# Attention epilogue: softmax normalisation moved from VectorE to GpSimd, with new staging buffers and semaphores

A Trainium2 kernel in raw Bass, reviewed for correctness before it was run.

## The reference

~~~python
import math
import jax, jax.numpy as jnp
from jax import lax
import numpy as np
D_MODEL = 1024
BATCH = 1
SEQ = 2048
DEPTH = 1
HEAD_DIM = 64
A_HEADS = 8
B_HEADS = 8
B_KV_HEADS = 2
IDX_HEADS = 4
IDX_DIM = 64
TOPK_MAX = 256
WINDOW = 128
BLOCK = 128
N_BUCKETS = 32
MAX_DISTANCE = 128
D_FF = 3072
CONV_W = 3
LN_EPS = 1e-5
ALPHA = (2 * DEPTH) ** 0.25
BETA = (8 * DEPTH) ** -0.25
A_Q = A_HEADS * HEAD_DIM
A_KV = HEAD_DIM
IDX_Q = IDX_HEADS * IDX_DIM
IDX_K = IDX_DIM
IDX_W = IDX_HEADS
B_Q = B_HEADS * HEAD_DIM
B_KV = B_KV_HEADS * HEAD_DIM
GATE = 2 * D_MODEL
IN_SIZES = (A_Q, A_KV, A_KV, IDX_Q, IDX_K, IDX_W, B_Q, B_KV, B_KV, GATE)
IN_VALUE_SLOTS = (2, 8)
D_IN = sum(IN_SIZES)
SPLIT_POINTS = tuple(int(c) for c in np.cumsum(IN_SIZES)[:-1])
kernel_name = "hybrid_dsa_swa_sink_gated_deepnorm"
def layer_norm(x, g, b):
    xf = x.astype(jnp.float32)
    mu = jnp.mean(xf, axis=-1, keepdims=True)
    var = jnp.mean(jnp.square(xf - mu), axis=-1, keepdims=True)
    return ((xf - mu) * lax.rsqrt(var + LN_EPS)).astype(x.dtype) * g + b
def t5_bucket(dist):
    max_exact = N_BUCKETS // 2
    d = jnp.maximum(dist, 0)
    df = jnp.maximum(d, 1).astype(jnp.float32)
    large = max_exact + (jnp.log(df / max_exact) / math.log(MAX_DISTANCE / max_exact)
                         * (N_BUCKETS - max_exact)).astype(jnp.int32)
    large = jnp.minimum(large, N_BUCKETS - 1)
    return jnp.where(d < max_exact, d, large)
def sparse_attention(q, k, v, qi, ki, wi, bias_a):
    bsz, s_len = q.shape[0], q.shape[1]
    topk = min(TOPK_MAX, s_len // 4)
    n_blk = s_len // BLOCK
    key_pos = jnp.arange(s_len, dtype=jnp.int32)
    scale = HEAD_DIM ** -0.5
    gather = jax.vmap(lambda t, idx: t[idx])
    def block(n):
        start = n * BLOCK
        qb = lax.dynamic_slice_in_dim(q, start, BLOCK, axis=1)
        qib = lax.dynamic_slice_in_dim(qi, start, BLOCK, axis=1)
        wib = lax.dynamic_slice_in_dim(wi, start, BLOCK, axis=1)
        q_pos = start + jnp.arange(BLOCK, dtype=jnp.int32)
        dots = jnp.einsum('bqhd,bkd->bqhk', qib, ki, preferred_element_type=jnp.float32)
        score = jnp.einsum('bqh,bqhk->bqk', wib.astype(jnp.float32), jax.nn.relu(dots))
        causal = key_pos[None, :] <= q_pos[:, None]
        score = jnp.where(causal[None], score, -jnp.inf)
        _, sel = lax.top_k(score, topk)
        valid = sel <= q_pos[None, :, None]
        kg = gather(k, sel)
        vg = gather(v, sel)
        logits = jnp.einsum('bqhd,bqkd->bhqk', qb, kg,
                            preferred_element_type=jnp.float32) * scale
        bias = bias_a[t5_bucket(q_pos[None, :, None] - sel)]
        logits = logits + jnp.transpose(bias, (0, 3, 1, 2)).astype(jnp.float32)
        logits = jnp.where(valid[:, None], logits, -jnp.inf)
        p = jax.nn.softmax(logits, axis=-1)
        return jnp.einsum('bhqk,bqkd->bqhd', p.astype(v.dtype), vg)
    out = lax.map(block, jnp.arange(n_blk, dtype=jnp.int32))
    return jnp.transpose(out, (1, 0, 2, 3, 4)).reshape(bsz, s_len, A_HEADS * HEAD_DIM)
def sliding_window_attention(q, k, v, sinks, bias_b):
    bsz, s_len = q.shape[0], q.shape[1]
    n_blk = s_len // BLOCK
    grp = B_HEADS // B_KV_HEADS
    scale = HEAD_DIM ** -0.5
    qb = q.reshape(bsz, n_blk, BLOCK, B_KV_HEADS, grp, HEAD_DIM)
    def band(t):
        tp = jnp.pad(t, ((0, 0), (BLOCK, 0), (0, 0), (0, 0)))
        tb = tp.reshape(bsz, n_blk + 1, BLOCK, B_KV_HEADS, HEAD_DIM)
        return jnp.concatenate([tb[:, :-1], tb[:, 1:]], axis=2)
    kb, vb = band(k), band(v)
    logits = jnp.einsum('bnqhgd,bnkhd->bnhgqk', qb, kb,
                        preferred_element_type=jnp.float32) * scale
    i = jnp.arange(BLOCK, dtype=jnp.int32)[:, None]
    j = jnp.arange(2 * BLOCK, dtype=jnp.int32)[None, :]
    dist = i + BLOCK - j
    bias = bias_b[t5_bucket(dist)]
    bias = jnp.transpose(bias, (2, 0, 1)).reshape(B_KV_HEADS, grp, BLOCK, 2 * BLOCK)
    key_pos = jnp.arange(n_blk, dtype=jnp.int32)[:, None, None] * BLOCK - BLOCK + j[None]
    mask = (dist >= 0)[None] & (dist < WINDOW)[None] & (key_pos >= 0)
    logits = jnp.where(mask[None, :, None, None], logits + bias.astype(jnp.float32), -jnp.inf)
    sink = sinks.astype(jnp.float32).reshape(B_KV_HEADS, grp)[None, None, :, :, None, None]
    m = jnp.maximum(jnp.max(logits, axis=-1, keepdims=True), sink)
    e = jnp.exp(logits - m)
    p = e / (jnp.sum(e, axis=-1, keepdims=True) + jnp.exp(sink - m))
    o = jnp.einsum('bnhgqk,bnkhd->bnqhgd', p.astype(v.dtype), vb)
    return o.reshape(bsz, s_len, B_HEADS * HEAD_DIM)
def token_mixer(x, w_in, w_pa, w_pb, w_o, sinks, rel_bias):
    bsz, s_len, _ = x.shape
    z = x @ w_in
    qa, ka, va, qi, ki, wi, qb, kb, vb, gate = jnp.split(z, SPLIT_POINTS, axis=-1)
    wi = wi * (IDX_HEADS ** -0.5 * IDX_DIM ** -0.5)
    ya = sparse_attention(qa.reshape(bsz, s_len, A_HEADS, HEAD_DIM), ka, va,
                          qi.reshape(bsz, s_len, IDX_HEADS, IDX_DIM), ki, wi,
                          rel_bias[:, :A_HEADS])
    yb = sliding_window_attention(qb.reshape(bsz, s_len, B_HEADS, HEAD_DIM),
                                  kb.reshape(bsz, s_len, B_KV_HEADS, HEAD_DIM),
                                  vb.reshape(bsz, s_len, B_KV_HEADS, HEAD_DIM),
                                  sinks, rel_bias[:, A_HEADS:])
    g = jax.nn.sigmoid(gate)
    merged = g[..., :D_MODEL] * (ya @ w_pa) + g[..., D_MODEL:] * (yb @ w_pb)
    return merged @ w_o
def conv_ffn(x, w_up, conv_w, conv_b, w_down):
    s_len = x.shape[1]
    u = x @ w_up
    up = jnp.pad(u, ((0, 0), (CONV_W - 1, 0), (0, 0)))
    c = conv_b + sum(up[:, j:j + s_len] * conv_w[j] for j in range(CONV_W))
    gte, val = c[..., :D_FF], c[..., D_FF:]
    return (jax.nn.gelu(gte) * val) @ w_down
def setup_inputs(seed: int = 0) -> dict:
    key = jax.random.key(seed)
    ks = jax.random.split(key, 16)
    f32 = jnp.float32
    nrm = lambda k, shape, s: jax.random.normal(k, shape, f32) * s
    col_scale = jnp.concatenate([
        jnp.full((n,), BETA if idx in IN_VALUE_SLOTS else 1.0, f32)
        for idx, n in enumerate(IN_SIZES)])
    return {
        "x": nrm(ks[0], (BATCH, SEQ, D_MODEL), 1.0),
        "w_in": nrm(ks[1], (DEPTH, D_MODEL, D_IN), D_MODEL ** -0.5) * col_scale,
        "w_pa": nrm(ks[2], (DEPTH, A_Q, D_MODEL), A_Q ** -0.5 * BETA),
        "w_pb": nrm(ks[3], (DEPTH, B_Q, D_MODEL), B_Q ** -0.5 * BETA),
        "w_o": nrm(ks[4], (DEPTH, D_MODEL, D_MODEL), D_MODEL ** -0.5 * BETA),
        "attn_sinks": nrm(ks[5], (DEPTH, B_HEADS), 0.5),
        "rel_bias": nrm(ks[6], (N_BUCKETS, A_HEADS + B_HEADS), 0.5),
        "ln1_g": 1.0 + nrm(ks[7], (DEPTH, D_MODEL), 0.02),
        "ln1_b": nrm(ks[8], (DEPTH, D_MODEL), 0.02),
        "w_up": nrm(ks[9], (DEPTH, D_MODEL, 2 * D_FF), D_MODEL ** -0.5 * BETA),
        "conv_w": nrm(ks[10], (DEPTH, CONV_W, 2 * D_FF), CONV_W ** -0.5),
        "conv_b": nrm(ks[11], (DEPTH, 2 * D_FF), 0.02),
        "w_down": nrm(ks[12], (DEPTH, D_FF, D_MODEL), D_FF ** -0.5 * BETA),
        "ln2_g": 1.0 + nrm(ks[13], (DEPTH, D_MODEL), 0.02),
        "ln2_b": nrm(ks[14], (DEPTH, D_MODEL), 0.02),
    }
def reference(x, w_in, w_pa, w_pb, w_o, attn_sinks, rel_bias, ln1_g, ln1_b,
              w_up, conv_w, conv_b, w_down, ln2_g, ln2_b):
    for l in range(DEPTH):
        mix = token_mixer(x, w_in[l], w_pa[l], w_pb[l], w_o[l], attn_sinks[l], rel_bias)
        x = layer_norm(ALPHA * x + mix, ln1_g[l], ln1_b[l])
        ffn = conv_ffn(x, w_up[l], conv_w[l], conv_b[l], w_down[l])
        x = layer_norm(ALPHA * x + ffn, ln2_g[l], ln2_b[l])
    return x
_drawn_inputs = setup_inputs
def setup_inputs(seed=0):
    import zlib
    import numpy as np
    out = dict(_drawn_inputs(seed))
    spreads = {}
    factors = {'w_pa': 4.281,
     'w_pb': 3.557,
     'w_o': 2.741,
     'attn_sinks': 29.528,
     'rel_bias': 7.048,
     'ln1_g': 7.754,
     'ln1_b': 8.184,
     'conv_b': 8.0,
     'ln2_g': 7.512,
     'ln2_b': 7.876}
    for name, (base, spread) in spreads.items():
        noise = np.random.default_rng([zlib.crc32(name.encode()), seed]).standard_normal(out[name].shape)
        drawn = base * np.exp(spread * noise) if base else spread * noise
        out[name] = __import__('jax').numpy.asarray(drawn.astype(out[name].dtype))
    for name, factor in factors.items():
        out[name] = (out[name] * factor).astype(out[name].dtype)
    return out
~~~

## The kernel before

This version passed the check below.

Parts that the change does not touch are left out, as marked.

~~~python
from contextlib import ExitStack
import concourse.bass as bass
from concourse import mybir
ALU = mybir.AluOpType
ACT = mybir.ActivationFunctionType
AX = mybir.AxisListType
F32 = mybir.dt.float32
F32R = mybir.dt.float32r
BF16 = mybir.dt.bfloat16
I32 = mybir.dt.int32
P = 128
SEQ, DM, DH = 2048, 1024, 64
NB = SEQ // P
KT = DM // P
HEADS = 8
QW = HEADS * P
IDX_HEADS, TOPK, WINDOW = 4, 256, 128
NBUCKET, MAXDIST = 32, 128
DFF = 3072
FT = DFF // P
ALPHA = 2.0 ** 0.25
EPS = 1e-5
SCALE = DH ** -0.5
C_QA, C_KA, C_QI, C_KI, C_WI, C_QB, C_KB, C_VB, C_G = 0, 512, 640, 896, 960, 964, 1476, 1604, 1732
D_IN = C_G + 2 * DM
NEG = -1.0e30
LOW = -3.0e38
CH = 512
NCH = SEQ // CH
BAND = 384
class Stage:
# ... lines 32 to 41 left out
    def sb(self, name, shape, dt):
        return self.ctx.enter_context(self.nc.sbuf_tensor(f"{self.name}_{name}", shape, dt))
    def ps(self, name, shape, dt=F32):
        return self.ctx.enter_context(self.nc.psum_tensor(f"{self.name}_{name}", shape, dt))
    def sem(self, name):
        self.sems.append(self.nc.alloc_semaphore(f"{self.name}_{name}"))
# ... lines 48 to 88 left out
def stage_project(nc, x, w_in, zt, xhi, xlo, ident):
    with Stage(nc, "prj") as s:
        RX = 3
# ... lines 92 to 102 left out
        G = 2 * NB
# ... lines 104 to 164 left out
def stage_index(nc, zt, score, ident):
    with Stage(nc, "idx") as s:
# ... lines 167 to 180 left out
        FIRST = TOPK // P
# ... lines 182 to 196 left out
        @block.gpsimd
        def _(pool):
            pool.memset(tri[:], 0.0).then_inc(tri0, 1)
            pool.wait_ge(tri0, 1)
            pool.affine_select(out=tri[:], in_=tri[:], pattern=[[-1, P]], compare_op=ALU.is_ge, fill=LOW,
                               base=0, channel_multiplier=1).then_inc(trid, 1)
        @block.scalar
        def _(act):
            for i in range(IDX_HEADS + 1):
                act.wait_ge(ld, 32 * (i + 1))
                act.activation(qst[:, i, :] if i < IDX_HEADS else khh[:], raw[:], ACT.Copy).then_inc(rd, 1)
            for i, (n, c, w) in enumerate(work):
                for h in range(IDX_HEADS):
# ... lines 210 to 214 left out
        def _(dve):
# ... lines 216 to 221 left out
            dve.tensor_scalar(wi[:], dots[:, 0, 0:NB * IDX_HEADS].rearrange("p (n h) -> p n h", n=NB),
                              IDX_HEADS ** -0.5 * DH ** -0.5, None, ALU.mult).then_inc(wiv, 1)
            dve.wait_ge(wiv, 1)
            dve.wait_ge(trid, 1)
            links = 0
            link = s.sem("link")
            for i, (n, c, w) in enumerate(work):
# ... lines 229 to 245 left out
                if diag:
                    dve.wait_ge(link, links)
                    dve.tensor_tensor(sc[:, i % 2, w - P:w], sc[:, i % 2, w - P:w], tri[:], ALU.add).then_inc(ac, 1)
        @block.tensor
        def _(pe):
# ... lines 251 to 264 left out
def stage_select(nc, w_in, zt, score, mask, xhi, xlo):
    with Stage(nc, "sel") as s:
# ... lines 267 to 275 left out
        GM = max(len(g) for g in groups)
        WIDE = max(sum((n + 1) * P for n in g) for g in groups)
# ... lines 278 to 328 left out
        @block.gpsimd
        def _(pool):
            for t in range(len(tiles)):
                pool.wait_ge(whid, t + 1)
                pool.tensor_tensor(wlo[:, t % 2], wraw[:, t % 2], f32(whi[:, t % 2]), ALU.subtract).then_inc(wlod, 1)
        @block.tensor
        def _(pe):
# ... lines 336 to 345 left out
        def _(dve):
# ... lines 347 to 352 left out
            for g, blocks in enumerate(groups):
# ... lines 354 to 372 left out
                STEPS = m + 5
                with dve.Fori(0, 31) as r:
# ... lines 375 to 377 left out
                    for i, n in enumerate(blocks):
# ... lines 379 to 381 left out
                        dve.tensor_scalar((gt, eq)[i % 2][:, 0:w], scs[:, off[i]:off[i] + w], cand[:, i:i + 1].bitcast(F32), 0.0,
                                          ALU.is_ge, ALU.add, accum_out=cnt[:, i:i + 1]).then_inc(dv, 1)
                    dve.wait_ge(dv, v0 + 1 + m)
                    dve.scalar_tensor_tensor(ok[:, 0:m], cnt[:, 0:m], TOPK - 0.5, neg[:, 0:m], ALU.is_ge, ALU.not_equal).then_inc(dv, 1)
                    dve.wait_ge(dv, v0 + 2 + m)
                    dve.tensor_scalar(okm[:, 0:m], ok[:, 0:m], -1.0, None, ALU.mult).then_inc(dv, 1)
                    dve.wait_ge(dv, v0 + 3 + m)
                    dve.scalar_tensor_tensor(thr[:, 0:m], okm[:, 0:m], bit[:, 0:1], thr[:, 0:m], ALU.bitwise_and, ALU.bitwise_or).then_inc(dv, 1)
                    dve.wait_ge(dv, v0 + 4 + m)
                    dve.tensor_scalar(bit[:, 0:1], bit[:, 0:1], 1, None, ALU.logical_shift_right).then_inc(dv, 1)
                    dve.wait_ge(dv, v0 + 5 + m)
                n_dv += 31 * STEPS
                v = link(dve.tensor_tensor(thr[:, 0:m], thr[:, 0:m], neg1[:, 0:m], ALU.add))
                dve.wait_ge(dv, v)
                for i, n in enumerate(blocks):
# ... lines 397 to 408 left out
                    if n_st:
                        dve.wait_ge(stm, n_st)
                    dve.tensor_scalar(msk[:, 0:w], sel[:, 0:w], -1.0, -NEG, ALU.add, ALU.mult).then_inc(mkd, 1)
                    n_st += 16
def stage_attend(nc, kind, zt, mask, bands, sinks, yt, ident):
    with Stage(nc, f"att{kind}") as s:
        KV = 1 + kind
        AHEAD = 1 + kind
        NQ = AHEAD + 1
        C_Q = C_QB if kind else C_QA
        KROW = [C_KB, C_KB + DH] if kind else [C_KA]
        VROW = C_VB if kind else C_KA
        khh = s.sb("khh", [P, KV, SEQ], F32R)
        klo = s.sb("klo", [P, KV, SEQ], F32R)
        vhi = s.sb("vhi", [P, KV, NB, P], F32R)
        vlo = s.sb("vlo", [P, KV, NB, P], F32R)
        bhi = s.sb("bhi", [P, 2, QW], F32R)
        blo = s.sb("blo", [P, 2, QW], F32R)
        bq = s.sb("bq", [P, HEADS, 2 * P], BF16)
        raw = s.sb("raw", [P, 2, QW], F32)
        qst = s.sb("qst", [P, NQ, QW], F32R)
        q2 = s.sb("q2", [P, NQ, QW], F32R)
        PS = 3 - kind
        pf = s.sb("pf", [P, PS, QW], F32)
        phi = s.sb("phi", [P, PS, QW], F32R)
        plo = s.sb("plo", [P, PS, QW], F32R)
        msk = s.sb("msk", [P, 2, SEQ], BF16)
        cm = s.sb("cm", [P, 2 * P], BF16)
        cm0 = s.sb("cm0", [P, 2 * P], BF16)
        idb = s.sb("idb", [P, P], BF16)
        idr = s.sb("idr", [P, P], F32R)
        nid = s.sb("nid", [P, P], F32)
        irep = s.sb("irep", [P, CH], BF16)
        ones = s.sb("ones", [P, P], F32R)
        dg = s.sb("dg", [P, QW], F32R)
        aux = s.sb("aux", [P, QW], F32)
        y = s.sb("y", [P, 4, P], F32)
        junk = s.sb("junk", [P, 2, CH], BF16)
        mx = s.sb("mx", [P, HEADS, NCH], F32)
        mm8 = s.sb("mm8", [P, HEADS], F32)
        snk = s.sb("snk", [P, HEADS], F32)
        sq = s.ps("sq", [P, 2, CH])
        stp = s.ps("stp", [P, 2, QW])
        ov = s.ps("ov", [P, QW])
        names = ("ld", "rnd", "kdone", "tp", "tpe", "vdone", "bdone", "c0", "cst", "snkl", "lq0", "lq1", "lm0", "lm1",
                 "qr", "qd", "sa", "sqd", "sqr", "dvl", "dgd", "nm", "q2d", "es", "std", "ex", "ph", "pl", "pv", "yd", "sty")
        S = {n: s.sem(n) for n in names}
        block = s.block()
        flat = pf[:, 0:2].rearrange("p a b -> p (a b)")
        banks = stp[:].rearrange("p a b -> p (a b)")
        keys = [list(range(max(0, n - 1) if kind else 0, n + 1)) for n in range(NB)]
        if kind:
            tops = [[(h, 0) for h in range(0, HEADS, 2)] for n in range(NB)]
        else:
            tops = [[(h, c) for h in range(HEADS) for c in range(-(-(n + 1) * P // CH))] for n in range(NB)]
        plan = []
        for n in range(AHEAD):
            plan += [("q", n, 0)] + [("top", n, x) for x in tops[n]] + [("max", n, 0)]
        order = [(n, i) for n in range(NB) for i in range(len(keys[n]))]
        plan.append(("logits", 0, 0))
        for g, (n, i) in enumerate(order):
            ahead = n + AHEAD
            if i == 0:
                todo = list(tops[ahead]) if ahead < NB else []
                per = -(-len(todo) // max(1, len(keys[n]) - 1))
                if todo:
                    plan.append(("q", ahead, 0))
            nxt = order[g + 1] if g + 1 < len(order) else None
            if nxt and nxt[0] == n:
                plan.append(("logits", *nxt))
# ... lines 479 to 498 left out
        def _(sp):
# ... lines 500 to 511 left out
            sp.wait_ge(S["bdone"], 1)
            src = bass.AP(tensor=bands.tensor, offset=(16 + 8 * kind) * P * BAND + P - 1,
                          ap=[[BAND - 1, P], [P * BAND, HEADS], [1, 2 * P]])
            sp.dma_start(flat.rearrange("p (h q) -> p h q", h=HEADS), src).then_inc(S["ld"], 16)
            sp.dma_start(snk[:], sinks.rearrange("(o h) -> o h", o=1).broadcast_to([P, HEADS])).then_inc(S["snkl"], 16)
            for n in range(NB + AHEAD):
                if n < NB:
                    if n >= 2:
                        sp.wait_ge(S["qd"], n - 1)
                    for half in range(2):
                        sp.dma_start(raw[half * DH:(half + 1) * DH, n % 2, :].rearrange("p (h q) -> p h q", h=HEADS),
                                     zt[C_Q:C_Q + HEADS * DH, n * P:(n + 1) * P].rearrange("(h d) q -> d h q", d=DH)
                                     ).then_inc(S[f"lq{n % 2}"], 16)
                    if n >= 2 and not kind:
                        sp.wait_ge(S["pv"], first_step[n - 1])
                        sp.dma_start(msk[:, n % 2, 0:(n + 1) * P], mask[n, :, 0:(n + 1) * P]).then_inc(S[f"lm{n % 2}"], 16)
                if n >= AHEAD:
                    b = n - AHEAD
                    sp.wait_ge(S["yd"], b + 1)
                    sp.dma_start(yt[kind, :, b * P:(b + 1) * P].rearrange("(a p) q -> p a q", p=P), y[:]).then_inc(S["sty"], 16)
            sp.wait_ge(S["sty"], 16 * NB)
        @block.gpsimd
        def _(pool):
            pool.memset(f32(klo[:]), 1.0).then_inc(S["c0"], 1)
            pool.memset(f32(vhi[:, :, :, DH:P]), 1.0).then_inc(S["cst"], 1)
            pool.memset(f32(vlo[:, :, :, DH:P]), 0.0).then_inc(S["cst"], 1)
            pool.memset(f32(ones[:]), 1.0).then_inc(S["cst"], 1)
            pool.memset(cm0[:], 0.0).then_inc(S["c0"], 1)
            pool.wait_ge(S["c0"], 2)
            pool.affine_select(out=cm[:], in_=cm0[:], pattern=[[-1, 2 * P]], compare_op=ALU.is_ge, fill=NEG,
                               base=P, channel_multiplier=1).then_inc(S["cst"], 1)
        @block.scalar
        def _(act):
            for i in range(KV):
                act.wait_ge(S["ld"], 32 * (i + 1))
                act.activation(khh[:, i, :], flat, ACT.Copy).then_inc(S["rnd"], 1)
            for t in range(4):
                act.wait_ge(S["tp"], t + 1)
                src = banks[:, t * CH:(t + 1) * CH].rearrange("p (n c) -> p n c", n=4)
                for g in range(KV):
                    c = g * DH if kind else DH
                    act.activation(vhi[:, g, 4 * t:4 * t + 4, 0:DH], src[:, :, c:c + DH], ACT.Copy).then_inc(S["tpe"], 1)
            act.wait_ge(S["ld"], 32 * KV + 16 + 32)
            act.activation(bhi[:].rearrange("p a b -> p (a b)"), flat, ACT.Copy).then_inc(S["rnd"], 1)
            act.wait_ge(S["ld"], 32 * KV + 16 + 32 + 16)
            act.activation(bq[:].rearrange("p a b -> p (a b)"), flat, ACT.Copy).then_inc(S["bdone"], 1)
            def queries(n):
                act.wait_ge(S[f"lq{n % 2}"], 32 * (n // 2 + 1))
                if n >= NQ:
                    act.wait_ge(S["std"], first_step[n - NQ + 1])
                act.activation(qst[:, n % NQ, :], raw[:, n % 2, :], ACT.Copy, scale=SCALE).then_inc(S["qr"], 1)
                act.activation(q2[0:DH, n % NQ, :], raw[0:DH, n % 2, :], ACT.Copy, scale=SCALE).then_inc(S["qr"], 1)
            def exponential(n, i):
                k = first_step[n] + i
                act.wait_ge(S["std"], k + 1)
                if k >= PS:
                    act.wait_ge(S["pv"], k - PS + 1)
                    act.wait_ge(S["pl"], k - PS + 1)
                act.activation(pf[:, k % PS, :], stp[:, k % 2, :], ACT.Exp).then_inc(S["ex"], 1)
                act.wait_ge(S["ex"], k + 1)
                act.activation(phi[:, k % PS, :], pf[:, k % PS, :], ACT.Copy).then_inc(S["ph"], 1)
                if kind and i == len(keys[n]) - 1:
                    act.wait_ge(S["sa"], n + 1)
                    act.activation(aux[DH:P, :], aux[DH:P, :], ACT.Exp).then_inc(S["es"], 1)
            act.wait_ge(S["bdone"], 2)
            for op, n, x in plan:
# ... lines 578 to 581 left out
                elif op == "max":
                    act.wait_ge(S["nm"], n + 1)
                    act.activation(q2[DH:P, n % NQ, :], sq[DH:P].rearrange("p a b -> p (a b)"), ACT.Copy).then_inc(S["q2d"], 1)
        @block.vector
        def _(dve):
            dve.wait_ge(S["c0"], 1)
            for i in range(KV):
                dve.wait_ge(S["rnd"], i + 1)
                dve.tensor_tensor(klo[0:DH, i, :], flat[0:DH], f32(khh[0:DH, i, :]), ALU.subtract).then_inc(S["kdone"], 1)
            for t in range(4):
                src = banks[:, t * CH:(t + 1) * CH].rearrange("p (n c) -> p n c", n=4)
                for g in range(KV):
                    c = g * DH if kind else DH
                    dve.wait_ge(S["tpe"], KV * (t + 1))
                    dve.tensor_tensor(vlo[:, g, 4 * t:4 * t + 4, 0:DH], src[:, :, c:c + DH], f32(vhi[:, g, 4 * t:4 * t + 4, 0:DH]),
                                      ALU.subtract).then_inc(S["vdone"], 1)
            dve.wait_ge(S["rnd"], KV + 1)
            dve.tensor_tensor(blo[:].rearrange("p a b -> p (a b)"), flat, f32(bhi[:].rearrange("p a b -> p (a b)")),
                              ALU.subtract).then_inc(S["bdone"], 1)
            dve.tensor_copy(idb[:], ident[:]).then_inc(S["cst"], 1)
            dve.tensor_copy(idr[:], ident[:]).then_inc(S["cst"], 1)
            dve.tensor_scalar(nid[:], ident[:], -1.0, None, ALU.mult).then_inc(S["cst"], 1)
            dve.tensor_copy(irep[:].rearrange("p (a b) -> p a b", a=4),
                            ident[:].rearrange("p (a b) -> p a b", a=1).broadcast_to([P, 4, P])).then_inc(S["cst"], 1)
            dve.wait_ge(S["cst"], 8)
            dve.wait_ge(S["snkl"], 16)
            links = 0
            def link(ins):
                nonlocal links
                links += 1
                ins.then_inc(S["dvl"], 1)
                dve.wait_ge(S["dvl"], links)
            def maxima(n, x):
                h, c = x
                k = bank[(n, x)]
                dve.wait_ge(S["sqd"], top_no[(n, x)] + 1)
                if kind:
                    w = P * min(2, n + 1)
                    dve.tensor_reduce(mm8[:, h:h + 2], sq[:, k, :].rearrange("p (a b) -> p a b", a=2)[:, :, 0:w],
                                      AX.X, ALU.max).then_inc(S["sqr"], 1)
                    return
                w = min(CH, (n + 1) * P - c * CH)
                if n >= 2:
                    dve.wait_ge(S[f"lm{n % 2}"], 16 * (n // 2))
                    m = msk[:, n % 2, c * CH:c * CH + w]
                else:
                    m = cm[:, P - n * P:2 * P]
                if top_no[(n, x)] >= 2:
                    dve.wait_ge(S["sqr"], top_no[(n, x)] - 1)
                dve.tensor_tensor_reduce(junk[:, top_no[(n, x)] % 2, 0:w], sq[:, k, 0:w], m, 1.0, 4 * NEG, ALU.add, ALU.max,
                                         mx[:, h, c:c + 1]).then_inc(S["sqr"], 1)
            def negmax(n):
                dve.wait_ge(S["sqr"], top_end[n])
                if kind:
                    link(dve.tensor_tensor(mm8[:], mm8[:], snk[:], ALU.max))
                else:
                    link(dve.tensor_reduce(mm8[:], mx[:, :, 0:-(-(n + 1) * P // CH)], AX.X, ALU.max))
                if n:
                    dve.wait_ge(S["nm"], n)
                dve.tensor_tensor(dg[:].rearrange("p (h q) -> p h q", h=HEADS),
                                  nid[:].rearrange("p (o q) -> p o q", o=1).broadcast_to([P, HEADS, P]),
                                  mm8[:].rearrange("p (h o) -> p h o", o=1).broadcast_to([P, HEADS, P]),
                                  ALU.mult).then_inc(S["dgd"], 1)
            def low_part(n, i):
                k = first_step[n] + i
                if kind and i == len(keys[n]) - 1:
                    dve.wait_ge(S["q2d"], n + 1)
                    dve.tensor_tensor(aux[DH:P].rearrange("p (h q) -> p h q", h=HEADS),
                                      f32(q2[DH:P, n % NQ, :]).rearrange("p (h q) -> p h q", h=HEADS),
                                      snk[DH:P].rearrange("p (h o) -> p h o", o=1).broadcast_to([DH, HEADS, P]),
                                      ALU.add).then_inc(S["sa"], 1)
                dve.wait_ge(S["ph"], k + 1)
                if k >= PS:
                    dve.wait_ge(S["pv"], k - PS + 1)
                dve.tensor_tensor(plo[:, k % PS, :], pf[:, k % PS, :], f32(phi[:, k % PS, :]), ALU.subtract).then_inc(S["pl"], 1)
            def finish(n):
                dve.wait_ge(S["pv"], first_step[n + 1])
                if kind:
                    dve.wait_ge(S["es"], n + 1)
                    link(dve.tensor_tensor(aux[DH:P, :], ov[DH:P, :], aux[DH:P, :], ALU.add))
                    link(dve.reciprocal(aux[0:DH, :], aux[DH:P, :]))
                else:
                    link(dve.reciprocal(aux[0:DH, :], ov[DH:P, :]))
                if n:
                    dve.wait_ge(S["sty"], 16 * n)
                o4 = ov[0:DH].rearrange("p (a e q) -> p a e q", a=4, e=2)
                r4 = aux[0:DH].rearrange("p (a e q) -> p a e q", a=4, e=2)
                link(dve.tensor_tensor(y[0:DH], o4[:, :, 0, :], r4[:, :, 0, :], ALU.mult))
                dve.tensor_tensor(y[DH:P], o4[:, :, 1, :], r4[:, :, 1, :], ALU.mult).then_inc(S["yd"], 1)
            for op, n, x in plan:
                if op == "logits" and n == 0 and x == 0:
                    low_part(0, 0)
                if op == "q":
                    dve.wait_ge(S["qr"], 2 * (n + 1))
                    dve.scalar_tensor_tensor(qst[DH:P, n % NQ, :], raw[DH:P, n % 2, :], SCALE, f32(qst[DH:P, n % NQ, :]),
                                             ALU.mult, ALU.subtract).then_inc(S["qd"], 1)
                elif op == "top":
                    maxima(n, x)
                elif op == "max":
                    negmax(n)
                elif op == "values":
                    if first_step[n] + x + 1 < len(order):
                        low_part(*order[first_step[n] + x + 1])
                    if x == len(keys[n]) - 1:
                        finish(n)
        @block.tensor
        def _(pe):
            pe.wait_ge(S["ld"], 32 * KV + 16)
            for t in range(4):
                for b in range(4):
                    n = 4 * t + b
                    last = pe.transpose(banks[:, n * P:(n + 1) * P], flat[:, n * P:(n + 1) * P], ident[:])
                last.then_inc(S["tp"], 1)
            pe.wait_ge(S["vdone"], 4 * KV)
            pe.wait_ge(S["bdone"], 2)
            pe.wait_ge(S["kdone"], KV)
            pe.wait_ge(S["cst"], 8)
            def free(key):
                for prev in before[key]:
                    if prev and prev[0] == "top":
                        pe.wait_ge(S["sqr"], top_no[prev[1:]] + 1)
                    elif prev:
                        pe.wait_ge(S["q2d"], prev[1] + 1)
            def dots(n, x):
                h, c = x
                k = bank[(n, x)]
                free((n, x))
                pe.wait_ge(S["qd"], n + 1)
                if kind:
                    lo = max(0, n - 1) * P
                    w = (n + 1) * P - lo
                    for e in range(2):
                        o = sq[:, k, 256 * e:256 * e + w]
                        pe.matmul(o, qst[0:DH, n % NQ, (h + e) * P:(h + e + 1) * P], khh[0:DH, h // 4, lo:lo + w],
                                  start=True, stop=False)
                        last = pe.matmul(o, idb[:], bq[:, h + e, 256 - w:256], start=False, stop=True)
                else:
                    lo, w = c * CH, min(CH, (n + 1) * P - c * CH)
                    a = max(lo, (n - 1) * P)
                    last = pe.matmul(sq[:, k, 0:w], qst[0:DH, n % NQ, h * P:(h + 1) * P], khh[0:DH, 0, lo:lo + w],
                                     start=True, stop=a >= lo + w)
                    if a < lo + w:
                        off = a - (n - 1) * P
                        last = pe.matmul(sq[:, k, a - lo:w], idb[:], bq[:, h, off:off + lo + w - a], start=False, stop=True)
                last.then_inc(S["sqd"], 1)
            def spread(n):
                free(n)
                pe.wait_ge(S["dgd"], n + 1)
                for g in range(2):
                    last = pe.matmul(sq[:, g, :], ones[:], dg[:, g * CH:(g + 1) * CH], start=True, stop=True)
                last.then_inc(S["nm"], 1)
            def logits(n, i):
                j = keys[n][i]
                k = first_step[n] + i
                near = n - j if n - j < 2 else None
                if k >= 2:
                    pe.wait_ge(S["ex"], k - 1)
                pe.wait_ge(S["q2d"], n + 1)
                masked = not kind and (n >= 2 or near == 0)
                for g in range(2):
                    o = stp[:, k % 2, g * CH:(g + 1) * CH]
                    ks = g * kind
                    cols = slice(g * CH, (g + 1) * CH)
                    pe.matmul(o, khh[:, ks, j * P:(j + 1) * P], qst[:, n % NQ, cols], start=True, stop=False)
                    last = pe.matmul(o, klo[0:DH + 1, ks, j * P:(j + 1) * P], q2[0:DH + 1, n % NQ, cols], start=False,
                                     stop=near is None and not masked)
                    if masked:
                        m = msk[:, n % 2, j * P:(j + 1) * P] if n >= 2 else cm[:, P:2 * P]
                        last = pe.matmul(o, m, irep[:], start=False, stop=near is None)
                    if near is not None:
                        pe.matmul(o, idr[:], bhi[:, near, cols], start=False, stop=False)
                        last = pe.matmul(o, idr[:], blo[:, near, cols], start=False, stop=True)
                last.then_inc(S["std"], 1)
            def values(n, i):
                j = keys[n][i]
                k = first_step[n] + i
                first, final = i == 0, i == len(keys[n]) - 1
                pe.wait_ge(S["ph"], k + 1)
                pe.wait_ge(S["pl"], k + 1)
                if first and n:
                    pe.wait_ge(S["yd"], n)
                for g in range(2):
                    cols = slice(g * CH, (g + 1) * CH)
                    v1, v2 = vhi[:, g * kind, j, :], vlo[:, g * kind, j, :]
                    pe.matmul(ov[:, cols], v1, phi[:, k % PS, cols], start=first, stop=False)
                    pe.matmul(ov[:, cols], v1, plo[:, k % PS, cols], start=False, stop=False)
                    last = pe.matmul(ov[:, cols], v2, phi[:, k % PS, cols], start=False, stop=final)
                last.then_inc(S["pv"], 1)
            for op, n, x in plan:
                if op == "top":
                    dots(n, x)
                elif op == "max":
                    spread(n)
                elif op == "logits":
                    logits(n, x)
                elif op == "values":
                    values(n, x)
def stage_merge(nc, x, zt, yt, w_pa, w_pb, w_o, ln_g, ln_b, x1):
    with Stage(nc, "mrg") as s:
        NQ, TQ = 4, CH
# ... lines 782 to 787 left out
        pr = s.sb("pr", [P, 2, 4, P], F32)
        ph = s.sb("ph", [P, 2, 4, P], F32R)
        pl = s.sb("pl", [P, 2, 4, P], F32R)
        gr = s.sb("gr", [P, 2, TQ], F32)
# ... lines 792 to 807 left out
        S = {n: s.sem(n) for n in names}
        block = s.block()
        @block.sync
        def _(sp):
            for i, v in enumerate((ln_g, ln_b)):
                sp.dma_start(gb[:, i, :], v.broadcast_to([P, DM])).then_inc(S["gbl"], 16)
            for q in range(NQ):
# ... lines 815 to 833 left out
                for t in range(4):
# ... lines 835 to 838 left out
                    if v:
                        sp.wait_ge(S["od"], v)
                        sp.dma_start(x1[(v - 1) * P:v * P, :], o[:]).then_inc(S["st"], 16)
            sp.wait_ge(S["od"], NB)
            sp.dma_start(x1[(NB - 1) * P:NB * P, :], o[:]).then_inc(S["st"], 16)
            sp.wait_ge(S["st"], 16 * NB)
        @block.scalar
        def _(act):
            for q in range(NQ):
# ... lines 848 to 852 left out
                for m in range(KT):
                    u = q * KT + m
                    act.wait_ge(S["pld"], 32 * (u + 1))
                    if u:
                        act.wait_ge(S["ab"], u)
                    act.activation(ph[:], pr[:], ACT.Copy).then_inc(S["pr"], 1)
                    act.wait_ge(S["gl"], 32 * (u + 1))
                    if u:
# ... lines 861 to 870 left out
        def _(dve):
            links = 0
            def link(ins):
                nonlocal links
                links += 1
                ins.then_inc(S["dvl"], 1)
                dve.wait_ge(S["dvl"], links)
            dve.memset(mhalf[:], -0.5).then_inc(S["mhd"], 1)
            dve.wait_ge(S["gbl"], 32)
            for q in range(NQ):
# ... lines 881 to 883 left out
                for m in range(KT):
                    u = q * KT + m
                    dve.wait_ge(S["pr"], u + 1)
                    dve.tensor_tensor(pl[:], pr[:], f32(ph[:]), ALU.subtract).then_inc(S["ps"], 1)
                    if q == 0:
                        dve.wait_ge(S["wr"], m + 1)
# ... lines 890 to 893 left out
                    for a in range(2):
                        dve.tensor_tensor(sg[:, a, :], pab[:, u % 2, a, :], sg[:, a, :], ALU.mult).then_inc(S["gd"], 1)
                    dve.wait_ge(S["gd"], 2 * (u + 1))
                    dve.tensor_tensor(mf[:], sg[:, 0, :], sg[:, 1, :], ALU.add).then_inc(S["md"], 1)
                    dve.wait_ge(S["mr"], u + 1)
                    dve.tensor_tensor(ml[:, m, :], mf[:], f32(mh[:, m, :]), ALU.subtract).then_inc(S["mu"], 2)
                for t in range(4):
                    v = 4 * q + t
                    dve.wait_ge(S["mo"], v + 1)
                    dve.wait_ge(S[f"xl{v % 2}"], 16 * (v // 2 + 1))
                    dve.scalar_tensor_tensor(r[:], xr[:, v % 2, :], ALPHA, mix[:, v % 2, :], ALU.mult, ALU.add).then_inc(S["rd"], 1)
                    dve.wait_ge(S["rd"], v + 1)
                    for i in range(2):
                        last = dve.bn_stats(stat[:, i, :], r[:, i * CH:(i + 1) * CH])
                    link(last)
                    link(dve.bn_aggr(mv[:], stat[:]))
                    dve.tensor_scalar(mv[:, 1:2], mv[:, 1:2], EPS, None, ALU.add).then_inc(S["ms"], 1)
                    dve.wait_ge(S["pw"], v + 1)
                    link(dve.tensor_scalar(r[:], r[:], mv[:, 0:1], rstd[:], ALU.subtract, ALU.mult))
                    link(dve.tensor_tensor(r[:], r[:], gb[:, 0, :], ALU.mult))
                    if v:
                        dve.wait_ge(S["st"], 16 * v)
                    dve.tensor_tensor(o[:], r[:], gb[:, 1, :], ALU.add).then_inc(S["od"], 1)
                    dve.wait_ge(S["od"], v + 1)
        @block.gpsimd
        def _(pool):
            pool.wait_ge(S["mhd"], 1)
            for v in range(NB):
                pool.wait_ge(S["ms"], v + 1)
                pool.tensor_tensor(rstd[:], mv[:, 1:2], mhalf[:], ALU.pow).then_inc(S["pw"], 1)
        @block.tensor
        def _(pe):
# ... lines 926 to 950 left out
def stage_ffn(nc, x1, w_up, conv_w, conv_b, w_down, ln_g, ln_b, ident, out):
    with Stage(nc, "ffn") as s:
        NH, TH = 2, SEQ // 2
        TB = TH // P
        G, R = 2, 3
        NS = FT
# ... lines 957 to 981 left out
        S = {n: s.sem(n) for n in names}
        block = s.block()
        NG = NS // G
# ... lines 985 to 1055 left out
        def _(dve):
            links = 0
            def link(ins):
                nonlocal links
                links += 1
                ins.then_inc(S["dvl"], 1)
                dve.wait_ge(S["dvl"], links)
            def add_down(j, hf):
                for b in range(TB):
                    v = j * TB + b
                    dve.wait_ge(S["dm"], v + 1)
                    dve.tensor_tensor(acc[:, b, :], dn[:, v % 2, :], acc[:, b, :], ALU.add).then_inc(S["da"], 1)
            def up_weights(k, a):
                dve.wait_ge(S["uhd"], 2 * k + a + 1)
# ... lines 1070 to 1074 left out
            for hf in range(NH):
# ... lines 1076 to 1084 left out
                for t in range(NS):
# ... lines 1086 to 1091 left out
                    for a in range(2):
# ... lines 1093 to 1101 left out
                        dve.scalar_tensor_tensor(c[:, a, :], u[:, a, 2:TH + 2], cw[:, 2, a, t:t + 1], c[:, a, :], ALU.mult,
                                                 ALU.add).then_inc(S["cv"], 1)
                    dve.wait_ge(S["ge"], k + 1)
                    dve.wait_ge(S["cv"], 2 * k + 2)
                    dve.tensor_tensor(c[:, 0, :], c[:, 0, :], c[:, 1, :], ALU.mult).then_inc(S["hm"], 1)
                    dve.wait_ge(S["hr"], k + 1)
                    dve.tensor_tensor(hl[:, k % R, :], c[:, 0, :], f32(hh[:, k % R, :]), ALU.subtract).then_inc(S["hs"], 1)
# ... lines 1109 to 1113 left out
                for b in range(TB):
# ... lines 1115 to 1119 left out
                    link(dve.bn_aggr(mv[:], stat[:]))
                    dve.tensor_scalar(mv[:, 1:2], mv[:, 1:2], EPS, None, ALU.add).then_inc(S["ms"], 1)
                    dve.wait_ge(S["pw"], v + 1)
                    link(dve.tensor_scalar(acc[:, b, :], acc[:, b, :], mv[:, 0:1], rstd[:], ALU.subtract, ALU.mult))
                    link(dve.tensor_tensor(acc[:, b, :], acc[:, b, :], gb[:, 0, :], ALU.mult))
                    dve.tensor_tensor(acc[:, b, :], acc[:, b, :], gb[:, 1, :], ALU.add).then_inc(S["od"], 1)
                    dve.wait_ge(S["od"], v + 1)
        @block.gpsimd
        def _(pool):
            pool.wait_ge(S["mhd"], 1)
            for v in range(NB):
                pool.wait_ge(S["ms"], v + 1)
                pool.tensor_tensor(rstd[:], mv[:, 1:2], mhalf[:], ALU.pow).then_inc(S["pw"], 1)
        @block.tensor
        def _(pe):
# ... lines 1135 to 1178 left out
def build(nc, x, w_in, w_pa, w_pb, w_o, attn_sinks, rel_bias, ln1_g, ln1_b, w_up, conv_w, conv_b, w_down, ln2_g, ln2_b,
          onehot, out):
    zt = nc.dram_tensor("zt", (D_IN, SEQ), F32).ap()
    score = nc.dram_tensor("score", (NB, P, SEQ), F32).ap()
    mask = nc.dram_tensor("mask", (NB, P, SEQ), BF16).ap()
    bands = nc.dram_tensor("bands", (2, 16, P, BAND), F32).ap()
    yt = nc.dram_tensor("yt", (2, HEADS * DH, SEQ), F32).ap()
    x1 = nc.dram_tensor("x1", (SEQ, DM), F32).ap()
    with nc.sbuf_tensor("ident", [P, P], F32) as ident, nc.sbuf_tensor("zero", [P, P], F32) as zero:
        with nc.semaphore("idz") as idz, nc.semaphore("idd") as idd, nc.Block() as block:
            @block.gpsimd
            def _(pool):
                pool.memset(zero[:], 0.0).then_inc(idz, 1)
                pool.wait_ge(idz, 1)
                pool.affine_select(out=ident[:], in_=zero[:], pattern=[[-1, P]], compare_op=ALU.not_equal, fill=1.0,
                                   base=0, channel_multiplier=1).then_inc(idd, 1)
                pool.wait_ge(idd, 1)
        stage_tables(nc, rel_bias, onehot, bands)
        with nc.sbuf_tensor("xhi", [P, KT, SEQ], F32R) as xhi, nc.sbuf_tensor("xlo", [P, KT, SEQ], F32R) as xlo:
# ... lines 1198 to 1222 left out
_INS = ["x", "w_in", "w_pa", "w_pb", "w_o", "attn_sinks", "rel_bias", "ln1_g", "ln1_b", "w_up", "conv_w", "conv_b",
        "w_down", "ln2_g", "ln2_b"]
def kernel(**inputs):
# ... lines 1226 to 1231 left out
    for name in _INS:
        a = _np.ascontiguousarray(inputs[name])
        arrays[f"in_{name}_dram"] = a
        args.append(nc.dram_tensor(f"in_{name}_dram", a.shape, _mybir.dt.from_np(a.dtype), kind="ExternalInput").ap())
    arrays["in_onehot_dram"] = _onehot()
    args.append(nc.dram_tensor("in_onehot_dram", (65, 2, BAND), F32, kind="ExternalInput").ap())
    out = nc.dram_tensor("out_0_dram", (1, SEQ, DM), F32, kind="ExternalOutput").ap()
# ... lines 1239 to 1242 left out
~~~

## The change

The change takes the reciprocal and the final multiply of `stage_attend` off VectorE. VectorE now only evacuates the accumulator `ov`: the values go to `y` and the denominators to a new tile `den`. GpSimd then raises `den` to the power -1 and scales `y` in place. TensorE may reuse `ov` as soon as the evacuation is counted on `ovr`, instead of waiting for the finished output on `yd`.

~~~diff
--- before.py
+++ after.py
@@ -440,19 +440,21 @@
         nid = s.sb("nid", [P, P], F32)
         irep = s.sb("irep", [P, CH], BF16)
         ones = s.sb("ones", [P, P], F32R)
         dg = s.sb("dg", [P, QW], F32R)
-        aux = s.sb("aux", [P, QW], F32)
+        aux = s.sb("aux", [P, QW], F32) if kind else None
         y = s.sb("y", [P, 4, P], F32)
+        den = s.sb("den", [P, 4, P], F32)
+        minus1 = s.sb("minus1", [P, 4, P], F32)
         junk = s.sb("junk", [P, 2, CH], BF16)
         mx = s.sb("mx", [P, HEADS, NCH], F32)
         mm8 = s.sb("mm8", [P, HEADS], F32)
         snk = s.sb("snk", [P, HEADS], F32)
         sq = s.ps("sq", [P, 2, CH])
         stp = s.ps("stp", [P, 2, QW])
         ov = s.ps("ov", [P, QW])
         names = ("ld", "rnd", "kdone", "tp", "tpe", "vdone", "bdone", "c0", "cst", "snkl", "lq0", "lq1", "lm0", "lm1",
-                 "qr", "qd", "sa", "sqd", "sqr", "dvl", "dgd", "nm", "q2d", "es", "std", "ex", "ph", "pl", "pv", "yd", "sty")
+                 "qr", "qd", "sa", "sqd", "sqr", "dvl", "dgd", "nm", "q2d", "es", "std", "ex", "ph", "pl", "pv", "ovr", "rc", "yd", "sty")
         S = {n: s.sem(n) for n in names}
         block = s.block()
         flat = pf[:, 0:2].rearrange("p a b -> p (a b)")
         banks = stp[:].rearrange("p a b -> p (a b)")
@@ -536,11 +538,18 @@
             pool.memset(f32(vhi[:, :, :, DH:P]), 1.0).then_inc(S["cst"], 1)
             pool.memset(f32(vlo[:, :, :, DH:P]), 0.0).then_inc(S["cst"], 1)
             pool.memset(f32(ones[:]), 1.0).then_inc(S["cst"], 1)
             pool.memset(cm0[:], 0.0).then_inc(S["c0"], 1)
+            pool.memset(minus1[:], -1.0).then_inc(S["cst"], 1)
             pool.wait_ge(S["c0"], 2)
             pool.affine_select(out=cm[:], in_=cm0[:], pattern=[[-1, 2 * P]], compare_op=ALU.is_ge, fill=NEG,
                                base=P, channel_multiplier=1).then_inc(S["cst"], 1)
+            pool.wait_ge(S["cst"], 9)
+            for n in range(NB):
+                pool.wait_ge(S["ovr"], 4 * (n + 1))
+                pool.tensor_tensor(den[:], den[:], minus1[:], ALU.pow).then_inc(S["rc"], 1)
+                pool.wait_ge(S["rc"], n + 1)
+                pool.tensor_tensor(y[:], y[:], den[:], ALU.mult).then_inc(S["yd"], 1)
         @block.scalar
         def _(act):
             for i in range(KV):
                 act.wait_ge(S["ld"], 32 * (i + 1))
@@ -602,9 +611,9 @@
             dve.tensor_copy(idr[:], ident[:]).then_inc(S["cst"], 1)
             dve.tensor_scalar(nid[:], ident[:], -1.0, None, ALU.mult).then_inc(S["cst"], 1)
             dve.tensor_copy(irep[:].rearrange("p (a b) -> p a b", a=4),
                             ident[:].rearrange("p (a b) -> p a b", a=1).broadcast_to([P, 4, P])).then_inc(S["cst"], 1)
-            dve.wait_ge(S["cst"], 8)
+            dve.wait_ge(S["cst"], 9)
             dve.wait_ge(S["snkl"], 16)
             links = 0
             def link(ins):
                 nonlocal links
@@ -655,20 +664,21 @@
                     dve.wait_ge(S["pv"], k - PS + 1)
                 dve.tensor_tensor(plo[:, k % PS, :], pf[:, k % PS, :], f32(phi[:, k % PS, :]), ALU.subtract).then_inc(S["pl"], 1)
             def finish(n):
                 dve.wait_ge(S["pv"], first_step[n + 1])
+                if n:
+                    dve.wait_ge(S["sty"], 16 * n)
                 if kind:
                     dve.wait_ge(S["es"], n + 1)
-                    link(dve.tensor_tensor(aux[DH:P, :], ov[DH:P, :], aux[DH:P, :], ALU.add))
-                    link(dve.reciprocal(aux[0:DH, :], aux[DH:P, :]))
-                else:
-                    link(dve.reciprocal(aux[0:DH, :], ov[DH:P, :]))
-                if n:
-                    dve.wait_ge(S["sty"], 16 * n)
-                o4 = ov[0:DH].rearrange("p (a e q) -> p a e q", a=4, e=2)
-                r4 = aux[0:DH].rearrange("p (a e q) -> p a e q", a=4, e=2)
-                link(dve.tensor_tensor(y[0:DH], o4[:, :, 0, :], r4[:, :, 0, :], ALU.mult))
-                dve.tensor_tensor(y[DH:P], o4[:, :, 1, :], r4[:, :, 1, :], ALU.mult).then_inc(S["yd"], 1)
+                oe = ov[:].rearrange("p (a e q) -> p a e q", a=4, e=2)
+                ae = aux[DH:P].rearrange("p (a e q) -> p a e q", a=4, e=2) if kind else None
+                for e in range(2):
+                    rows = slice(e * DH, (e + 1) * DH)
+                    if kind:
+                        dve.tensor_tensor(den[rows], oe[DH:P, :, e, :], ae[:, :, e, :], ALU.add).then_inc(S["ovr"], 1)
+                    else:
+                        dve.tensor_copy(den[rows], oe[DH:P, :, e, :]).then_inc(S["ovr"], 1)
+                    dve.tensor_copy(y[rows], oe[0:DH, :, e, :]).then_inc(S["ovr"], 1)
             for op, n, x in plan:
                 if op == "logits" and n == 0 and x == 0:
                     low_part(0, 0)
                 if op == "q":
@@ -694,9 +704,9 @@
                 last.then_inc(S["tp"], 1)
             pe.wait_ge(S["vdone"], 4 * KV)
             pe.wait_ge(S["bdone"], 2)
             pe.wait_ge(S["kdone"], KV)
-            pe.wait_ge(S["cst"], 8)
+            pe.wait_ge(S["cst"], 9)
             def free(key):
                 for prev in before[key]:
                     if prev and prev[0] == "top":
                         pe.wait_ge(S["sqr"], top_no[prev[1:]] + 1)
@@ -758,9 +768,9 @@
                 first, final = i == 0, i == len(keys[n]) - 1
                 pe.wait_ge(S["ph"], k + 1)
                 pe.wait_ge(S["pl"], k + 1)
                 if first and n:
-                    pe.wait_ge(S["yd"], n)
+                    pe.wait_ge(S["ovr"], 4 * n)
                 for g in range(2):
                     cols = slice(g * CH, (g + 1) * CH)
                     v1, v2 = vhi[:, g * kind, j, :], vlo[:, g * kind, j, :]
                     pe.matmul(ov[:, cols], v1, phi[:, k % PS, cols], start=first, stop=False)
~~~

## The check

The check is the build for the chip, then a run in the instruction-level simulator with its race detector on. The run must end, and the outputs must be finite and agree with the reference within bounds. The ways it can end:

A. it passes
B. a data race: two accesses to the same memory (SBUF, PSUM or DRAM) that nothing orders, a PSUM bank conflict among them
C. a semaphore race: a wait that different increments can meet, or an increment or clear that is not ordered with a wait and can change what the wait sees
D. deadlock or hang: instructions wait on each other for ever, whether the build finds the cycle, the simulator stops, or the run times out
E. NaN or inf turns up in an output or on the way
F. wrong values: finite, but they differ from the reference by more than the check allows
G. a read of memory that was never written or still holds another tile's data, or an access out of bounds
H. the build refuses the kernel: no space, an operand or instruction that the hardware rules do not allow, or a check of the builder such as low-precision accumulation
I. the chip stops the program with an error

## The review, before the run

**Constants.** `cst` used to reach 8: four from GpSimd and four from VectorE. The `minus1` memset makes it 9, and the waits shown on VectorE, TensorE and the new GpSimd one all ask for 9. VectorE posts its four before it waits, so there is no cycle.

**`ov` (PSUM).** TensorE writes it and VectorE reads it after `dve.wait_ge(S["pv"], first_step[n + 1])`. Each `finish` makes exactly four `ovr` increments, two per `e`. `values(n, 0)` waits for `4 * n`, so every read of block n-1 is over before `start=first` overwrites. No bank conflict follows.

**`den` and `y`.**
- GpSimd starts at `ovr >= 4 * (n + 1)`, waits on `rc` between the power and the multiply, and posts one `yd` per block.
- SyncE waits for `yd >= b + 1`, stores, and posts 16 on `sty`.
- VectorE's next `finish` waits for `sty >= 16 * n` before it touches either tile. That chain also covers GpSimd's reads of `den`.
- Only one store is in flight at a time.

**Deadlock.** `finish(n)` waits for store n-1. SyncE issues that store in its iteration n-1+AHEAD, behind `qd` and `pv` counts already reached. The old `finish` had the same `sty` wait. No new cycle appears.

**Layout.** Head 2a+e goes to rows `e * DH` onward in column group a, as before. Both halves of `den` and `y` are written, so nothing is read unwritten. Partition-shifted PSUM reads existed before. The `den` add takes one PSUM and one SBUF input, both starting at partition 64.

**Space.** For kind 1 the stage comes to about 172 KB per partition, against about 208 KiB usable. For kind 0, dropping `aux` (4 KiB) pays for `den` and `minus1`. Every `aux` use shown is under `if kind`.

**Numerics.** The denominators are positive sums, so power -1 is finite. The power op on GpSimd with fp32 SBUF operands is already used for `rstd`.

**`aux` for kind 1 is the least trusted place.** In `low_part`, VectorE writes `aux[DH:P]`. ScalarE applies Exp in place and posts `es`. `finish` then reads it as `ae`.
- The old code wrapped both readers in `link(...)`, so VectorE waited for their completion. The new adds only post `ovr`, and VectorE never waits on `ovr`.
- For n up to 13 the next writer is probably still ordered. The "q" op posts `qd`, TensorE waits for it in `dots`, and VectorE waits for `sqd` in `maxima`. This assumes the hidden plan lines put those tops ahead of "values".
- At the tail there is no such path. With AHEAD = 2 and NB = 16, blocks 14 and 15 have no block ahead, so no "q", "top" or "max" op is emitted.
- At values(13, 1) VectorE runs `low_part(14, 0)` and then `finish(13)`, which reads `aux`. At values(14, 0) it runs `low_part(14, 1)`, which overwrites `aux[DH:P]`.
- The only wait between them is `S["q2d"] >= 15`, which ScalarE reached much earlier. Blocks 14 to 15 repeat the pattern.

This is a write after read on one engine. An in-order datapath should still give the right values, so the question is what the race detector requires. The code around it guards such pairs:
- `junk` is never read, yet its reuse waits on `sqr`.
- The shift of `bit` waits for its reader.
- `dve.wait_ge(S["od"], v + 1)` in the merge stage appears to protect only the reuse of `r`.

These suggest that program order on VectorE alone does not satisfy the detector. The `junk` guard is write after write, however, so an exemption for write after read remains possible. The Trainium skill's VectorE page shows that the per-op drain does not make a same-engine read-after-write safe; it does not settle this weaker hazard.

Chances: A 0.41, B 0.50, C 0.02, D 0.02, E 0.01, F 0.01, G 0.01, H 0.02, I 0.00.

Forecast: B

## The result

The version failed with a data race.

~~~text
RaceCondition: Single-core race (core 0)
WRITE(att1_aux) without proper synchronization with prior op READ(att1_aux) which is DVE instruction #2674, but this WRITE is only synchronized with DVE instructions through #2672.
Prior Instruction I-13627 : DVE TensorTensor wait:S[att1_es]>=14 out=[dt.float32@att1_den_set:[[512, 64], [1, 512]]] in=[dt.float32@att1_ov_set+65536:[[1024, 64], [256, 4], [1, 128]], dt.float32@att1_aux_set+65536:[[1024, 64], [256, 4], [1, 128]]] op=AluOpType.add  update:S[att1_ovr]++1
Current Instruction I-13632 : DVE TensorTensor wait:S[att1_q2d]>=15 out=[dt.float32@att1_aux_set+65536:[[1024, 64], [1, 1024]]] in=[dt.float32@att1_q2_set+198656:[[3072, 64], [1, 1024]], dt.float32@att1_snk_set+512:[[8, 64], [1, 8], [0, 128]]] op=AluOpType.add  update:S[att1_sa]++1
~~~

## The repair

A later version passed the same check. Against the failing version:

~~~diff
--- before.py
+++ after.py
@@ -649,18 +649,20 @@
                     dve.wait_ge(S["nm"], n)
                 dve.tensor_tensor(dg[:].rearrange("p (h q) -> p h q", h=HEADS),
                                   nid[:].rearrange("p (o q) -> p o q", o=1).broadcast_to([P, HEADS, P]),
                                   mm8[:].rearrange("p (h o) -> p h o", o=1).broadcast_to([P, HEADS, P]),
                                   ALU.mult).then_inc(S["dgd"], 1)
             def low_part(n, i):
                 k = first_step[n] + i
                 if kind and i == len(keys[n]) - 1:
                     dve.wait_ge(S["q2d"], n + 1)
+                    if n:
+                        dve.wait_ge(S["ovr"], 4 * n)
                     dve.tensor_tensor(aux[DH:P].rearrange("p (h q) -> p h q", h=HEADS),
                                       f32(q2[DH:P, n % NQ, :]).rearrange("p (h q) -> p h q", h=HEADS),
                                       snk[DH:P].rearrange("p (h o) -> p h o", o=1).broadcast_to([DH, HEADS, P]),
                                       ALU.add).then_inc(S["sa"], 1)
                 dve.wait_ge(S["ph"], k + 1)
                 if k >= PS:
                     dve.wait_ge(S["pv"], k - PS + 1)
                 dve.tensor_tensor(plo[:, k % PS, :], pf[:, k % PS, :], f32(phi[:, k % PS, :]), ALU.subtract).then_inc(S["pl"], 1)
             def finish(n):
~~~

## Why

The fault lies in kind 1, over `aux[DH:P]`. `low_part` writes it at the last key block of block n, ScalarE applies Exp to it in place, and `finish(n)` reads it as `ae`. In the old `finish` both readers went through `link(...)`, so VectorE waited on `dvl` for their completion. The change replaced them with two adds of this form:

`dve.tensor_tensor(den[rows], oe[DH:P, :, e, :], ae[:, :, e, :], ALU.add).then_inc(S["ovr"], 1)`

GpSimd and TensorE wait on `ovr`; VectorE does not. The next write in `low_part` waited only for `dve.wait_ge(S["q2d"], n + 1)`. That semaphore tells of ScalarE's copy into `q2`, not of the readers of `aux`.

The message fixes the trip.
- The prior instruction waits for `S[att1_es]>=14`. `finish(n)` waits for `n + 1`, so n is 13. Its output starts at the first partition of `den` and its `aux` offset has no column part, so it is the e = 0 add.
- The current instruction waits for `S[att1_q2d]>=15`, so it is the `aux` write of block 14.
- `keys[14]` has two entries, so that write is in `low_part(14, 1)`, which VectorE runs at values(14, 0). `finish(13)` ran just before, at values(13, 1).

VectorE has therefore been shown nothing that says the add is done. The detector reports ordering only through #2672, while the reader is #2674.

The report falls at block 14 and not earlier because of the lookahead. With `AHEAD` = 2 and `NB` = 16, block 13 still has an `ahead` of 15, so a "q" op is planned. Its VectorE instruction posts `qd`, TensorE waits for that in `dots`, and VectorE waits for `sqd` in `maxima`. The `link` in `negmax` is a further wait on a later VectorE instruction. Block 14 has `ahead` = 16, so `todo` is empty and none of these ops are planned. The order that earlier trips had was incidental. Where these ops stand among the "values" ops is partly in lines left out, so this account is read from the visible plan code and agrees with the report.

The repair is two lines before the write:

`if n:`
`dve.wait_ge(S["ovr"], 4 * n)`

Each `finish` posts four increments on `ovr`, the first and third from the adds that read `aux`. For n = 14 the wait is for 56, which is all four from each of `finish(0)` to `finish(13)`. Both readers are then complete before the write. `n = 0` has no earlier reader. VectorE issues `finish(n - 1)` ahead of this write in its own code order, so the wait cannot block for ever. This is a real ordering on the readers' completion, not a silenced check, and the repaired version passed.

The rest of the change has no part in the fault. That covers the `pow` and multiply on GpSimd, `minus1`, the `cst` count of 9, `rc`, and TensorE's wait for `4 * n` before it reuses `ov`. All of it is unchanged in the passing version.

The evidence does not say what #2672 and #2673 are. It also does not show whether the e = 1 add would have been reported next; it had no more protection than the e = 0 add, and the repair covers both.

## On a chip

Harm on a chip is unproved and looks unlikely: this is a write after a read on one in-order engine, and by the code at least one VectorE copy stands between the second reader and the write. The Trainium skill's VectorE page measures stale data for a same-engine read after a write with no semaphore, and says one intervening VectorE instruction removed it; it measures nothing for this opposite hazard. No chip run is shown.

## The review in hindsight

The review was right in letter, buffer and trip. The deciding step was to ask what the removed `link(...)` calls had ordered besides the data they passed on: "The new adds only post `ovr`, and VectorE never waits on `ovr`." It then followed the remaining order trip by trip and found where it ends: "At the tail there is no such path." The pair it named, `finish(13)` reading `aux` and `low_part(14, 1)` overwriting it, with `q2d >= 15` as the only wait, is the pair in the report.

What it left open was whether the detector accepts program order on VectorE for a write after a read, and it kept 0.41 for a pass. The report settles that: the detector does not accept it. The code before the change pointed that way, as the review noted, with its waits on `od` and on the reader of `bit`. Calling the plan's hidden lines an assumption was sound. No real flaw shows.

## What to carry to other kernels

When a change removes a wait on an engine's own instruction, list every later reuse of the buffers that instruction read, not only the use of its result. In this run the race detector did not take VectorE's program order as ordering a write after a read: the write needed a wait, direct or through other engines, that follows the reader's completion. Trace the last trips of a software-pipelined loop separately, because the lookahead work whose waits ordered the earlier trips can be absent there, as it was here. A semaphore that the readers already post may serve; check that the engine that overwrites the buffer waits on it, and for a count that cannot be reached before every reader is done.
